# A change to a kernel

A Trainium2 kernel in raw Bass. Each change is traced through the code before it is run; then its result is given, and at the end why.

## The inputs

From the reference program:

~~~python
D_MODEL = 1024
BATCH = 1
SEQ = 512
DEPTH = 2
HEAD_DIM = 64
D_FF = 4 * D_MODEL
RMS_EPS = 1e-6
RWKV_HEADS = 8
RWKV_WIDTH = RWKV_HEADS * HEAD_DIM
RWKV_DECAY_LORA = 64
RWKV_A_LORA = 64
RWKV_GATE_LORA = 128
RWKV_GN_EPS = 6.4e-4
RWKV_SIZES = (RWKV_WIDTH, RWKV_WIDTH, RWKV_WIDTH, RWKV_DECAY_LORA, RWKV_A_LORA, RWKV_GATE_LORA)
RWKV_COLS = sum(RWKV_SIZES)
GDN_HEADS = 8
GDN_WIDTH = GDN_HEADS * HEAD_DIM
GDN_CONV = 4
GDN_CHUNK = 64
GDN_SIZES = (3 * GDN_WIDTH, GDN_HEADS, GDN_HEADS, GDN_WIDTH)
GDN_COLS = sum(GDN_SIZES)
EVEN_COLS = RWKV_COLS + GDN_COLS
EVEN_MIX_WIDTH = RWKV_WIDTH + GDN_WIDTH
DSA_HEADS = 8
DSA_KV_HEADS = 2
DSA_GROUP = DSA_HEADS // DSA_KV_HEADS
DSA_WIDTH = DSA_HEADS * HEAD_DIM
IDX_HEADS = 8
IDX_DIM = 64
DSA_TOPK_MAX = 256
DSA_Q_BLOCK = 128
MOBA_HEADS = 8
MOBA_WIDTH = MOBA_HEADS * HEAD_DIM
MOBA_BLOCK = 256
MOBA_TOPK = 3
MOBA_Q_BLOCK = 32
ODD_COLS = sum(ODD_SIZES)
ODD_MIX_WIDTH = DSA_WIDTH + MOBA_WIDTH
~~~

The reference program's inputs, by name, type and shape:

~~~text
x: float32 [1, 512, 1024]
norm1_g: float32 [2, 1024]
norm2_g: float32 [2, 1024]
mlp_w1: float32 [2, 1024, 4096]
mlp_w2: float32 [2, 4096, 1024]
ev_w_in: float32 [1, 1024, 3856]
ev_w_out: float32 [1, 1024, 1024]
rwkv_mu: float32 [1, 1792]
rwkv_w0: float32 [1, 512]
rwkv_w2: float32 [1, 64, 512]
rwkv_a0: float32 [1, 512]
rwkv_a2: float32 [1, 64, 512]
rwkv_g2: float32 [1, 128, 512]
rwkv_k_k: float32 [1, 512]
rwkv_k_a: float32 [1, 512]
rwkv_r_k: float32 [1, 8, 64]
rwkv_lnx_w: float32 [1, 512]
rwkv_lnx_b: float32 [1, 512]
gdn_conv_w: float32 [1, 4, 1536]
gdn_a_log: float32 [1, 8]
gdn_dt_bias: float32 [1, 8]
gdn_norm_w: float32 [1, 64]
od_w_in: float32 [1, 1024, 2888]
od_w_out: float32 [1, 1024, 1024]
dsa_q_norm: float32 [1, 64]
dsa_k_norm: float32 [1, 64]
idx_k_ln_w: float32 [1, 64]
idx_k_ln_b: float32 [1, 64]
moba_q_norm: float32 [1, 64]
moba_k_norm: float32 [1, 64]
~~~

## The kernel

This version passes the check below. Parts that the changes do not touch are left out, as marked.

~~~python
from contextlib import ExitStack, contextmanager
import numpy as np
import concourse.bass as bass
from concourse import mybir
F32 = mybir.dt.float32
F32R = mybir.dt.float32r
I32 = mybir.dt.int32
ALU = mybir.AluOpType
ACT = mybir.ActivationFunctionType
AX = mybir.AxisListType
P = 128
SEQ = 512
D = 1024
DFF = 4096
HD = 64
# ... lines 16 to 64 left out
def trunk_kernel(nc, a, out):
    ctx = ExitStack()
    with ctx:
        def sem(name):
            return ctx.enter_context(nc.semaphore(name))
# ... lines 70 to 80 left out
        def parts(name, a_, n, w):
            return ctx.enter_context(nc.sbuf_tensor(name, [P, a_, n, w], F32R))
        AH, AL, HL, HH = (parts(n_, 1, KT, W)[:, 0] for n_ in ("a_hi", "a_lo", "h_lo", "h_hi"))
        WHB, WLB = (ctx.enter_context(nc.sbuf_tensor(n_, [P, 2, KT * USLOT], F32R)) for n_ in ("w_hi", "w_lo"))
        ps = ctx.enter_context(nc.psum_tensor("ps", [P, 8, 512], F32))
        bank = [ps[:, i, :] for i in range(8)]
# ... lines 87 to 165 left out
        HALVES = (slice(0, HD), slice(HD, P))
# ... lines 167 to 185 left out
        VR, VG, KGT, KTOK, BTOK, QIR, QIG = ([by_head(home("even")), by_head(home("odd"))] for _ in range(7))
        EUP, EDN = (home("last", 2 * PAIRS * CW).rearrange("p (j q t) -> p j q t", j=PAIRS, q=2) for _ in range(2))
        X1R, UN, VN, OR, OSQ, OSQG = (by_head(home("odd")) for _ in range(6))
# ... lines 189 to 275 left out
        (f_grow, f_kt, f_vr, f_vg, f_btok, f_ktok, f_kk, f_bd, f_kd, f_mkv, f_ks, f_u, f_y,
         f_qs, f_sr, f_sg, f_or, f_og, f_tr, f_tg) = (sem(n) for n in (
             "f_grow f_kt f_vr f_vg f_btok f_ktok f_kk f_bd f_kd f_mkv f_ks f_u f_y "
             "f_qs f_sr f_sg f_or f_og f_tr f_tg").split())
        (e_diff, e_dn, e_up, e_ra, e_kb, e_gtri, e_dsub, e_dt, r_kt, r_vr, r_vg, r_btok, r_ktok,
         r_kk, r_lt, r_rbm, r_kd, r_mkv, r_x1, r_ks, r_u, r_y, r_rs, e_state, e_og, e_oc,
         e_sqg, e_sqr, e_var, e_ln, e_rstd, e_on, r_tr, r_tg) = (sem(n) for n in (
             "e_diff e_dn e_up e_ra e_kb e_gtri e_dsub e_dt r_kt r_vr r_vg r_btok r_ktok "
             "r_kk r_lt r_rbm r_kd r_mkv r_x1 r_ks r_u r_y r_rs e_state e_og e_oc "
# ... lines 285 to 417 left out
        def _(pe):
# ... lines 419 to 519 left out
            for c in range(4):
                for i, part in enumerate(HALVES):
# ... lines 522 to 533 left out
            for part in HALVES:
                for i, rows in enumerate(HALVES):
# ... lines 536 to 564 left out
            def head_products(s, b, lhs, span, done):
                two = span.rearrange("p (a n) -> p a n", a=2)
                for j in range(PAIRS):
                    for k, first in ((0, 0), (1, 0), (0, 1), (1, 1)):
                        p = k ^ first
                        part = HALVES[p]
                        at = j * W + s * P + k * HD
                        mm = pe.matmul(ps[HALVES[k], b + p, j * P:(j + 1) * P].rearrange("p (a t) -> p a t", a=2),
                                       lhs[part, j, toks(s, k)], two[part, :, at:at + HD], start=True, stop=True)
                mm.then_inc(done, 1)
            def both_halves(b, mats, vals, start):
                for h_ in range(NH):
                    j, q = h_ // 2, h_ % 2
                    for part in HALVES:
                        mm = pe.matmul(ps[part, b, h_ * HD:(h_ + 1) * HD], mats[part, j, q, :], vals[part, j, q, :],
                                       start=(start and h_ == 0), stop=True, skip_group_check=True)
                return mm
            def one_half(k, b, mats, vals):
                part = HALVES[k]
                for h_ in range(NH):
                    j, q = h_ // 2, h_ % 2
                    mm = pe.matmul(ps[part, b, h_ * HD:(h_ + 1) * HD], mats[part, j, q, :], vals[part, j, q, :],
                                   start=True, stop=True)
                return mm
            def by_state(s, k, col, lhs, state, b=4):
                for j in range(PAIRS):
                    for p in range(2):
                        mm = pe.matmul(ps[HALVES[k], b + p, col + j * HD:col + (j + 1) * HD],
                                       lhs[HALVES[p], j, toks(s, k)], state[HALVES[p], j, :], start=True, stop=True)
                return mm
            def here(x, s):
                return x[:, :, s * P:(s + 1) * P]
            def turned_inputs(s):
                pe.wait_ge(e_gtri, s + 1)
                if s > 0:
                    pe.wait_ge(r_mkv, s)
                pe.matmul(bank[2], HEADS2, GTRI.rearrange("p j q t -> p (j q t)"), start=True, stop=True)\
                  .then_inc(f_grow, 1)
                turn(3, here(GK, s), f_kt)
                if s > 0:
                    pe.wait_ge(inv_done, 2 * s)
                turn(0, here(V, s), f_vr)
                turn(1, here(GV, s), f_vg)
            def scaled_inputs(s):
                pe.wait_ge(e_dsub, s + 1)
                pe.wait_ge(e_kb, s + 1)
                turn(2, here(B, s), f_btok)
                pe.wait_ge(r_kt, s + 1)
                turn(3, here(K, s), f_ktok)
                pe.wait_ge(r_vr, s + 1)
                pe.wait_ge(r_vg, s + 1)
                head_products(s, 0, GK, QC_KC, f_kk)
            def lower_products(s):
                pe.wait_ge(e_ra, s + 1)
                pe.wait_ge(r_btok, s + 1)
                pe.wait_ge(r_ktok, s + 1)
                head_products(s, 2, B, AD_RD, f_bd)
            def key_products(s):
                pe.wait_ge(r_kk, s + 1)
                head_products(s, 0, K, AD_RD, f_kd)
            def key_values(s):
                pe.wait_ge(r_lt, s + 1)
                pe.wait_ge(r_rbm, s + 1)
                pe.wait_ge(r_kd, s + 1)
                pe.wait_ge(r_rk, s + 1)
                both_halves(2, MK, VR[s % 2], True).then_inc(f_mkv, 1)
            def below_blocks(s, lev):
                n = 2 * LAST * s + 2 * lev
                for g, (lt, ti) in enumerate(((LTR, TIR), (LTG, TIG))):
                    pe.wait_ge(inv_t, n + (2 if lev == 0 else g + 1))
                    both_halves(g, lt, ti, True).then_inc(inv_x, 1)
            def joined_blocks(s, lev):
                n = 2 * LAST * s + 2 * lev
                for g, (qi, xm) in enumerate(((QIR, XMR), (QIG, XMG))):
                    pe.wait_ge(inv_xm, n + g + 1)
                    if lev == 0:
                        pe.wait_ge(inv_q0, 2 * s + 2)
                    else:
                        pe.wait_ge(inv_q, 2 * (LAST - 1) * s + 2 * (lev - 1) + g + 1)
                    if lev < LAST - 1:
                        both_halves(g, qi[s % 2], xm, True).then_inc(inv_y, 1)
                    else:
                        both_halves(g, xm, qi[s % 2], True).then_inc(inv_y, 1)
            def state_reads(s, k):
                c = 2 * s + k
                pe.wait_ge(e_state, c + 1)
                if s == TT - 1:
                    by_state(s, k, 0, KK, SR)
                    by_state(s, k, 4 * HD, GK, SG).then_inc(f_ks, 1)
                    return
                for col, state, near, far in ((0, SR, KK, R), (4 * HD, SG, GK, GQ)):
                    for j in range(PAIRS):
                        for lhs, out_k in ((near, k), (far, 1 - k)):
                            for p in range(2):
                                mm = pe.matmul(ps[HALVES[out_k], 4 + p, col + j * HD:col + (j + 1) * HD],
                                               lhs[HALVES[p], j, toks(s, k)], state[HALVES[p], j, :],
                                               start=True, stop=True)
                                if col and j == PAIRS - 1 and p == 1:
                                    mm.then_inc(f_ks if out_k == k else f_qs, 1)
            def solved(s, k):
                c = 2 * s + k
                if k == 0 and s > 0:
                    pe.wait_ge(r_tr, s)
                    pe.wait_ge(r_tg, s)
# ... lines 669 to 674 stand in the diff
                    cols = slice(h_ * HD, (h_ + 1) * HD)
                    for b, half, mats, vals, done in ((6, k, QIR[s % 2], X1R, f_u), (7, 1 - k, QIG[s % 2], VG[s % 2], f_y)):
                        mm = pe.matmul(ps[HALVES[half], b, cols], mats[rows, j, q, :], vals[rows, j, q, :],
                                       start=True, stop=True)
                        if h_ == NH - 1:
                            mm.then_inc(done, 1)
            def state_sums(s, k, reads_above=True):
                c, part = 2 * s + k, HALVES[k]
                if reads_above:
                    pe.wait_ge(r_rs, c + 1)
                def outer(b, lhs, rhs, start):
                    for j in range(PAIRS):
                        for p in range(2):
                            mm = pe.matmul(ps[HALVES[p], b, j * HD:(j + 1) * HD], lhs[part, j, p, :],
                                           rhs[part, j, p, :], start=(start and j == 0), stop=True,
                                           skip_group_check=True)
                    return mm
                outer(4, KTOK[s % 2], VR[s % 2], True)
                pe.wait_ge(r_u, c + 1)
                outer(4, BTOK[s % 2], UN, False).then_inc(f_sr, 1)
                pe.wait_ge(r_y, c + 1)
                outer(5, KGT[s % 2], VN, True).then_inc(f_sg, 1)
            def half_added(k, b, mats, vals):
                part = HALVES[k]
                for h_ in range(NH):
                    j, q = h_ // 2, h_ % 2
                    mm = pe.matmul(ps[part, b, h_ * HD:(h_ + 1) * HD], mats[part, j, q, :], vals[part, j, q, :],
                                   start=False, stop=True, skip_group_check=True)
                return mm
            def last_reads(s, k):
                by_state(s, k, 0, R, SR, SPARE[k])
                by_state(s, k, 4 * HD, GQ, SG, SPARE[k]).then_inc(f_qs, 1)
# ... lines 707 to 715 stand in the diff
                pe.wait_ge(masked, 3 * (s + 1))
                both_halves(6, RK[s], VR[s % 2], True)
                both_halves(6, RBM[s], UN, False).then_inc(f_or, 1)
                both_halves(7, GRK[s], VN, True).then_inc(f_og, 1)
            def turned_out(s):
                pe.wait_ge(e_on, 2 * s + 1)
                turn(6, OR.rearrange("p j q v -> p j (q v)"), f_tr)
                pe.wait_ge(e_on, 2 * s + 2)
                turn(7, OG.rearrange("p j q v -> p j (q v)"), f_tg)
            for s in range(TT):
                m, behind = s - 1, s > 0
                turned_inputs(s)
                if behind:
                    state_reads(m, 0)
                if s > 1:
                    turned_out(s - 2)
                scaled_inputs(s)
                if behind:
                    solved(m, 0)
                lower_products(s)
                if behind:
                    state_sums(m, 0)
                key_products(s)
                if behind:
                    state_reads(m, 1)
                key_values(s)
                below_blocks(s, 0)
                if behind:
                    solved(m, 1)
                joined_blocks(s, 0)
                if behind:
                    state_sums(m, 1)
                    chunk_out(m)
                for lev in range(1, LAST - 1):
                    below_blocks(s, lev)
                    joined_blocks(s, lev)
                below_blocks(s, LAST - 1)
                if s == TT - 1:
                    pe.wait_ge(r_mkv, TT)
                    state_reads(s, 0)
                    last_reads(s, 0)
                    turned_out(m)
                joined_blocks(s, LAST - 1)
            s = TT - 1
            pe.wait_ge(r_rs, 2 * s + 1)
            pe.wait_ge(masked, 3 * TT)
            both_halves(LAST_OR, RK[s], VR[s % 2], True)
            pe.wait_ge(r_tr, s)
            pe.wait_ge(r_tg, s)
            pe.wait_ge(inv_done, 2 * s + 2)
            last_chunk(s, 0)
            state_sums(s, 0, False)
            half_added(0, LAST_OR, RBM[s], UN)
            state_reads(s, 1)
            last_reads(s, 1)
            last_chunk(s, 1)
            pe.wait_ge(r_u, 2 * s + 2)
            half_added(1, LAST_OR, RBM[s], UN).then_inc(f_or, 1)
            one_half(0, 7, GRK[s], VN)
            pe.wait_ge(r_y, 2 * s + 2)
            one_half(1, 7, GRK[s], VN).then_inc(f_og, 1)
            keep_busy(bank[3], 5)
            pe.wait_ge(e_on, 2 * s + 1)
            turn(7, OG.rearrange("p j q v -> p j (q v)"), f_tg)
            pe.wait_ge(e_on, 2 * s + 2)
            turn(6, OR.rearrange("p j q v -> p j (q v)"), f_tr)
            keep_busy(bank[3], 1)
            pe.wait_ge(e_state, 2 * TT)
            pe.wait_ge(r_tr, TT)
            pe.wait_ge(r_tg, TT)
            pe.wait_ge(bank_read, Q0)
            pe.sem_inc(bank_filled, Q0)
            def split_unit(u, q, xh, xl, dyn_u=0, dyn_q=0, waits=None, ks=tuple(range(KT))):
                pe.wait_ge(lo_ready, dyn_u + (u + 1))
                for b in range(2):
                    cols = slice(b * P, (b + 1) * P)
                    products(take(q + b, dyn_q)[:, :],
                             [(k, w_high(u)[:, k, cols], w_low(u)[:, k, cols], xh[:, k, :], xl[:, k, :])
                              for k in ks], waits if b == 0 else None).then_inc(bank_filled, 1)
            def half_tile(o, half, wh, wl, xh, xl, waits=None, between=None):
                x_cols = columns_of(half)
                for k in range(KT):
                    if waits is not None:
                        pe.wait_ge(h_hi, waits + k + 1)
                    pe.matmul(o[:, x_cols], wh[:, k, :], xh[:, k, x_cols], start=(k == 0), stop=False)
                    pe.matmul(o[:, x_cols], wl[:, k, :], xh[:, k, x_cols], start=False, stop=False)
                if between is not None:
                    between()
                for k in range(KT):
                    if waits is not None:
                        pe.wait_ge(h_lo, waits + k + 1)
                    mm = pe.matmul(o[:, x_cols], wh[:, k, :], xl[:, k, x_cols], start=False, stop=(k == KT - 1))
                return mm
            def turned_tiles(half, tiles_):
                for b in tiles_:
                    k = 4 * half + b
                    pe.wait_ge(bank_read, 48 + q_m2[1] + max(k, 3) + 1)
                    if half == 1 and b == 0:
                        pe.wait_ge(fin_act, TT)
                    for i in range(TT):
                        mm = pe.transpose(bank[(q_m2[1] + i) % 8][:, b * P:(b + 1) * P],
                                          XT[:, k, i * P:(i + 1) * P], IDENT)
                        if b == 3:
                            mm.then_inc(fin_turned, 1)
            def by_halves():
                u0 = u_mlp[0] + 6
                for half in range(2):
                    for v, (wh, wl) in enumerate(((w_high(u0), w_low(u0)), (packed_in(AH), packed_in(AL)))):
                        if half == 0:
                            pe.wait_ge(lo_ready, 24 + (u0 + v + 1))
                        for b in range(2):
                            q = q_m2[0] + 4 + 2 * v + b
                            o = take(q, 48) if half == 0 else bank[q % 8]
                            if half == 1:
                                pe.wait_ge(cols_added, 2 * v + b + 1)
                            cols = slice(b * P, (b + 1) * P)
                            sums = (lambda: half_sums(0)) if half == 1 and v == 0 and b == 0 else None
                            half_tile(o, half, wh[:, :, cols], wl[:, :, cols], HH, HL, between=sums)\
                                .then_inc(half_filled if half == 0 else bank_filled, 1)
            def mlp(l):
                def quarter(i, first):
                    for v in range(first, 4):
                        split_unit(u_mlp[l] + v, q_m1[l] + 2 * v, AH, AL, i * 8, i * 16)
                    hidden = (lambda k: pe.wait_ge(h1_hi, i * 8 + (32 * l + k + 1)),
                              lambda k: pe.wait_ge(h1_ready, i * 8 + (32 * l + 4 + k + 1)))
                    for v in range(4):
                        split_unit(u_mlp[l] + 4 + v, q_m2[l] + 2 * v, HH, HL, i * 8, i * 16,
                                   hidden if v == 0 else None)
                n, u = 2 * l + 1, u_mlp[l]
                pe.wait_ge(lo_ready, u + 1)
                sums, tile0, tile1 = take(q_norm[n]), take(q_m1[l]), take(q_m1[l] + 1)
                for k in range(KT):
                    pe.wait_ge(h_hi, split_to(n) + k + 1)
                    for b, o in enumerate((tile0, tile1)):
                        cols = slice(b * P, (b + 1) * P)
                        pe.matmul(o[:, :], w_high(u)[:, k, cols], AH[:, k, :], start=(k == 0), stop=False)
                        pe.matmul(o[:, :], w_low(u)[:, k, cols], AH[:, k, :], start=False, stop=False)
                pe.wait_ge(sq_sum, sums_to(n + 1))
                pe.matmul(sums[:, :], ONES, SQ[n][:, 0, :], start=True, stop=True).then_inc(bank_filled, 1)
                for b, o in enumerate((tile0, tile1)):
                    cols = slice(b * P, (b + 1) * P)
                    for k in range(KT):
                        pe.wait_ge(h_lo, split_to(n) + k + 1)
# ... lines 859 to 1026 left out
        def _(act):
# ... lines 1028 to 1036 left out
            def norm(n, ready, between=lambda k: None):
                for k in range(KT):
                    act.wait_ge(bank_read, ready + k + 1)
                    act.activation(SQ[n][:, k, :], XT[:, k, :], ACT.Square).then_inc(squares, 1)
                    act.activation(AH[:, k, :], XT[:, k, :], ACT.Copy,
# ... lines 1042 to 1049 left out
            def weight_hi(u, dyn=0, q_done=None, dyn_q=0):
# ... lines 1051 to 1054 left out
                act.activation(w_high(u)[:, :, 0:w], RAW[:, u % 2, :, 0:w], ACT.Copy).then_inc(hi_ready, 1)
            def spare_hi():
# ... lines 1057 to 1059 left out
                act.activation(packed_in(AH), RAW[:, u % 2, :, 0:UW], ACT.Copy).then_inc(hi_ready, 1)
            def h_split(half):
                cols = columns_of(half)
                for k in range(KT):
                    act.wait_ge(h_ready, half * KT + k + 1)
                    act.activation(HH[:, k, cols], SQ[2][:, k, cols], ACT.Copy).then_inc(h_hi, 1)
# ... lines 1066 to 1085 left out
            def tile_hi(u):
# ... lines 1087 to 1090 left out
                act.activation(PWH[:, tile_slot(u), :, 0:w], PRAW[:, u % 2, :, 0:w], ACT.Copy).then_inc(pw_hi, 1)
# ... lines 1092 to 1109 left out
            for k in range(KT):
                act.wait_ge(p_filled, pq["x"] + k + 1)
                act.activation(PH[:, k, :], bank[(pq["x"] + k) % 8], ACT.Copy, scale=pc("norm1", k)).then_inc(p_hi, 1)
# ... lines 1113 to 1125 left out
            for x in range(len(tiles)):
# ... lines 1127 to 1149 left out
                if x == 7:
                    for c in range(4):
                        q = pq["g"] + c
                        act.wait_ge(p_filled, q + 1)
                        act.activation(G[:, c, :], bank[q % 8], ACT.Copy).then_inc(p_read[1], 1)
# ... lines 1155 to 1157 left out
                if x == 15:
# ... lines 1159 to 1161 left out
                    for p, part in enumerate(HALVES):
# ... lines 1163 to 1191 left out
            def flat4(x):
                return x.rearrange("p j q t -> p (j q t)")
            def row_exp(s):
                act.wait_ge(e_dsub, s + 1)
                act.activation(flat4(DT), flat4(DT), ACT.Exp).then_inc(e_dt, 1)
                if s > 1:
                    turned_out(s - 2)
            def token_rows(s):
                if s == 0:
                    row_exp(s)
                act.wait_ge(f_vr, s + 1)
                act.activation(flat4(VR[s % 2]), bank[0], ACT.Copy).then_inc(r_vr, 1)
                act.wait_ge(f_vg, s + 1)
                act.activation(flat4(VG[s % 2]), bank[1], ACT.Copy).then_inc(r_vg, 1)
                if s > 0:
                    row_exp(s)
                act.wait_ge(f_btok, s + 1)
                act.activation(flat4(BTOK[s % 2]), bank[2], ACT.Copy).then_inc(r_btok, 1)
                act.wait_ge(f_ktok, s + 1)
                act.activation(flat4(KTOK[s % 2]), bank[3], ACT.Copy).then_inc(r_ktok, 1)
            def product_of(b, w):
                return ps[:, b:b + 2, :].rearrange("p q (j w t) -> p j q w t", j=PAIRS, w=2)[:, :, :, w, :]
            def lower_rows(s):
                act.wait_ge(f_bd, s + 1)
                act.activation(LTR, product_of(2, 0), ACT.Copy, scale=-1.0).then_inc(r_lt, 1)
                act.activation(RBM[s], product_of(2, 1), ACT.Copy).then_inc(r_rbm, 1)
            def key_values(s):
                act.wait_ge(r_kd, s + 1)
                act.activation(RK[s], product_of(0, 1), ACT.Copy).then_inc(r_rk, 1)
                act.wait_ge(f_mkv, s + 1)
                act.activation(MKV[s], by_head(bank[2]), ACT.Copy).then_inc(r_mkv, 1)
            def solved(s, k):
                c, part = 2 * s + k, HALVES[k]
                act.wait_ge(f_qs, c + 1)
                act.activation(RQ[part, :, :], ps[HALVES[1 - k], 4:6, :], ACT.Copy).then_inc(r_rs, 1)
                act.wait_ge(f_u, c + 1)
                act.activation(flat4(UN)[part, :], ps[part, 6, :], ACT.Copy, scale=-1.0).then_inc(r_u, 1)
                act.wait_ge(f_y, c + 1)
                act.activation(flat4(VN)[part, :], ps[HALVES[1 - k], 7, :], ACT.Copy).then_inc(r_y, 1)
            def every_other(x, lev):
                return x.rearrange("p (n u b) -> p n u b", u=2, b=2 << lev)[:, :, 0, :]
            def below_blocks(s, lev):
                for g, xm in enumerate((XMR, XMG)):
                    act.wait_ge(inv_x, 2 * LAST * s + 2 * lev + g + 1)
                    if s == lev == 0:
                        act.activation(flat4(xm), bank[g], ACT.Copy).then_inc(inv_xm, 1)
                    else:
                        act.activation(every_other(flat4(xm), lev), every_other(bank[g], lev), ACT.Copy)\
                           .then_inc(inv_xm, 1)
            def out_squares(s):
                act.wait_ge(e_og, s + 1)
                act.activation(OSQG, by_head(bank[7]), ACT.Square).then_inc(e_sqg, 1)
                act.wait_ge(e_oc, s + 1)
                act.activation(OSQ, by_head(bank[6]), ACT.Square).then_inc(e_sqr, 1)
            def out_rms(s):
                act.wait_ge(e_var, 2 * s + 1)
                act.activation(RSTD[:, 0:NH], VAR[:, 0:NH], ACT.Ln, bias=GN_EPS, scale=1.0 / HD).then_inc(e_ln, 1)
                act.wait_ge(e_var, 2 * s + 2)
                act.activation(RSTD[:, NH:2 * NH], VAR[:, NH:2 * NH], ACT.Ln, bias=RMS_EPS, scale=1.0 / HD)\
                   .then_inc(e_ln, 1)
                act.wait_ge(e_ln, 2 * s + 2)
                act.activation(RSTD, RSTD, ACT.Exp, scale=-0.5).then_inc(e_rstd, 1)
            def turned_out(s):
                rows = slice(s * P, (s + 1) * P)
                act.wait_ge(f_tr, s + 1)
                for j in range(4):
                    last = act.activation(R[:, j, rows], bank[6][:, j * P:(j + 1) * P], ACT.Identity,
                                          bias=pc("lnx_b", j), scale=pc("lnx_w", j))
                last.then_inc(r_tr, 1)
                act.wait_ge(f_tg, s + 1)
                act.activation(GQ[:, :, rows], bank[7].rearrange("p (j t) -> p j t", j=4),
                               ACT.Copy, scale=pc2(GDNN)).then_inc(r_tg, 1)
            def last_out_of_state(k):
                c, part = 2 * TT - 2 + k, HALVES[k]
                act.wait_ge(f_qs, c + 1)
                act.activation(RQ[part, :, :], ps[part, SPARE[k]:SPARE[k] + 2, :], ACT.Copy).then_inc(r_rs, 1)
            def last_solved(k):
                c, part = 2 * TT - 2 + k, HALVES[k]
                act.wait_ge(f_u, c + 1)
                act.activation(flat4(UN)[part, :], ps[part, 6, :], ACT.Copy, scale=-1.0).then_inc(r_u, 1)
                if k == 1:
# ... lines 1273 to 1279 stand in the diff
                act.wait_ge(e_oc, TT)
                act.activation(OSQ, by_head(bank[LAST_OR]), ACT.Square).then_inc(e_sqr, 1)
                act.wait_ge(e_og, TT)
                act.activation(OSQG, by_head(bank[7]), ACT.Square).then_inc(e_sqg, 1)
            decays(0)
            for c in range(4):
                act.wait_ge(p_read[0], p_reads(pq["Z"] + c))
                act.activation(Z[:, c, :], Z[:, c, :], ACT.Silu).then_inc(conv_used, 1)
            act.activation(SPARE_EXP, ONES[:, 0:4], ACT.Exp)
            for s in range(TT):
                m, behind = s - 1, s > 0
                token_rows(s)
                if behind:
                    solved(m, 0)
                lower_rows(s)
                key_values(s)
                below_blocks(s, 0)
                if behind:
                    solved(m, 1)
                if s < TT - 1:
                    decays(s + 1)
                below_blocks(s, 1)
                below_blocks(s, 2)
                if s == TT - 1:
                    out_squares(m)
                below_blocks(s, 3)
                if s == TT - 1:
                    out_rms(m)
                elif behind:
                    out_squares(m)
                below_blocks(s, 4)
                if s == TT - 1:
                    last_out_of_state(0)
                    turned_out(m)
                elif behind:
                    out_rms(m)
            last_solved(0)
            act.activation(UNUSED, ONES[:, 0:4], ACT.Ln)
            last_solved(1)
            weight_hi(0)
            last_squares()
            out_rms(TT - 1)
            def norm_and_weights(l, n):
                def between(k):
                    if k % 2 == 1:
                        weight_hi(u_out[l] + k // 2 + 2, q_done=q_out[l] + k)
                norm(n, q_out[l], between)
            def mlp(l):
                def quarter(i, units):
                    for v in range(8):
                        if v < 4:
                            for b in (2 * v, 2 * v + 1):
                                sq = SQT[:, b % 4, :]
                                act.wait_ge(bank_read, i * 16 + (q_m1[l] + b + 1))
                                act.activation(sq, sq, ACT.Square).then_inc(h1_sq, 1)
                                act.wait_ge(h1_sq, i * 8 + (32 * l + b + 1))
                                act.activation(HH[:, b, :], sq, ACT.Copy).then_inc(h1_hi, 1)
                        if v < units:
                            weight_hi(u_mlp[l] + 2 + v, i * 64, q_m1[l] + 2 * v + 1, i * 16)
                with act.Fori(0, 3) as i:
                    quarter(i, 8)
                quarter(3, 5 if l == 0 else 6)
            for k in MIXED:
                act.wait_ge(mix_ready, 2 * TT - 1 if k >= 4 else 2 * TT)
                act.activation(HH[:, k, :], (R if k < 4 else GQ)[:, k % 4, :], ACT.Copy).then_inc(mix_hi, 1)
            weight_hi(1)
            norm_and_weights(0, 1)
            mlp(0)
            spare_hi()
            for k in range(4):
                act.wait_ge(bank_read, q_norm[2] - 8 + k + 1)
                act.activation(SQ[2][:, k, :], XT[:, k, :], ACT.Square).then_inc(squares, 1)
            weight_hi(u_ikv, q_done=q_norm[2] - 5)
            half_square(0, 4)
            half_square(0, 5)
            act.activation(UNUSED, ONES[:, 0:4], ACT.Ln)
            half_square(0, 6)
            half_square(0, 7)
            half_rms(0)
            half_square(1, 4)
# ... lines 1360 to 1366 left out
            def evacuate(q, tile):
                filled(q)
                act.activation(L1[:, tile, :], src(q)[:, :], ACT.Copy).then_inc(bank_read, 1)
            def value_rows(v):
                filled(q_v[v])
                for i in range(2):
                    vin = src(q_v[v])[:, i * VIW:i * VIW + P].rearrange("p (g d) -> p g d", g=2)
                    act.activation(VALL[:, 2 * v + i, 0:512].rearrange("p (g r d) -> p g r d", g=2, r=4),
                                   vin.unsqueeze(2).broadcast_to([P, 2, 4, HD]), ACT.Copy)
                act.activation(IW[:, 2 * v:2 * v + 2, :],
                               src(q_v[v])[:, 0:2 * VIW].rearrange("p (i c) -> p i c", i=2)[:, :, P:VIW],
                               ACT.Copy, scale=float(NH) ** -0.5).then_inc(bank_read, 1)
# ... lines 1379 to 1389 left out
            def mv(v):
                for i in range(TT):
                    q = q_mv[v * TT + i]
                    filled(q)
                    act.activation(VALL[:, i, 512 + v * UW:512 + (v + 1) * UW],
                                   src(q)[:, 0:UW], ACT.Copy).then_inc(bank_read, 1)
# ... lines 1396 to 1458 left out
            def out_turned(n):
# ... lines 1460 to 1464 left out
                act.activation(PT[b % 2][0][:, 0:i + 1, rows],
                               bank[4][:, 0:wdt].rearrange("p (s t) -> p s t", t=P),
                               ACT.Copy).then_inc(at_pt[0], 1)
            def sums_out(b):
# ... lines 1469 to 1471 left out
                act.activation(RB, bank[SUMS][:, :], ACT.Copy).then_inc(at_rb, 1)
            def mixed(b):
                act.wait_ge(at_pv, b + 1)
                act.activation(HH[:, b, :], PV[b % 2], ACT.Copy).then_inc(mix_hi, 1)
# ... lines 1476 to 1490 left out
            for i in range(TT):
                act.wait_ge(fin_turned, i + 1)
                act.activation(OUTT[:, i, 0:512], src(q_m2[1] + i)[:, :], ACT.Copy).then_inc(fin_act, 1)
            for i in (0, 2):
                act.wait_ge(fin_turned, TT + i + 1)
                act.activation(OUTT[:, i, 512:D], src(q_m2[1] + i)[:, :], ACT.Copy).then_inc(fin_act, 1)
# ... lines 1497 to 1499 left out
        def _(dve):
# ... lines 1501 to 1660 left out
            def product_of(b, w):
                return ps[:, b:b + 2, :].rearrange("p q (j w t) -> p j q w t", j=PAIRS, w=2)[:, :, :, w, :]
            def state_read(part, col):
                return ps[part, 4:6, col:col + 4 * HD].rearrange("p q (j v) -> p j q v", j=PAIRS)
# ... lines 1665 to 1690 left out
            def lower_products(s):
                dve.wait_ge(r_kk, s + 1)
                dve.wait_ge(inv_eye, 2 * s + 1)
                dve.copy_predicated(QIG[s % 2], blocks(MERGE[:, 0, :]), LTG).then_inc(inv_q0, 1)
                dve.wait_ge(r_lt, s + 1)
                dve.wait_ge(inv_eye, 2 * s + 2)
                dve.copy_predicated(QIR[s % 2], blocks(MERGE[:, 0, :]), LTR).then_inc(inv_q0, 1)
# ... lines 1698 to 1702 left out
            def flat4(x):
                return x.rearrange("p j q t -> p (j q t)")
            def first_inverse(s):
                for g, (ti, qi) in enumerate(((TIG, QIG), (TIR, QIR))):
                    dve.wait_ge(inv_q0, 2 * s + g + 1)
                    dve.transpose(flat4(ti), flat4(qi[s % 2])).then_inc(inv_t, 1)
            def joined_blocks(s, lev):
                n = 2 * LAST * s + 2 * lev
                inner = lev < LAST - 1
                for g, x in enumerate((TIR, TIG) if inner else (QIR[s % 2], QIG[s % 2])):
                    dve.wait_ge(inv_y, n + g + 1)
                    u, b = int(not inner), 2 << lev
                    new, made = (y.rearrange("p (h n u b) -> p h n u b", h=NH, u=2, b=b)[:, :, :, u, :]
                                 for y in (flat4(x), bank[g]))
# ... lines 1717 to 1719 left out
                if inner:
                    for g, (ti, qi) in enumerate(((TIR, QIR), (TIG, QIG))):
                        dve.wait_ge(inv_t, n + 2 + g + 1)
                        dve.transpose(flat4(qi[s % 2]), flat4(ti)).then_inc(inv_q, 1)
            def state_reads(s, k):
                c, part = 2 * s + k, HALVES[k]
                dve.wait_ge(f_ks, c + 1)
                dve.wait_ge(r_mkv, s + 1)
                dve.tensor_tensor(X1R[part], state_read(part, 0), MKV[s][part], add).then_inc(r_x1, 1)
                reads = state_read(part, 4 * HD)
                t.link(dve.tensor_tensor(reads, reads, per_head(EG, s, part=part), mul))
                dve.tensor_tensor(VG[s % 2][part], VG[s % 2][part], reads, sub).then_inc(r_ks, 1)
            def solved(s, k):
                c, part = 2 * s + k, HALVES[k]
                dve.wait_ge(f_qs, c + 1)
                t.link(dve.tensor_tensor(SG, SG, per_state(ESTATE, c), mul))
            def state_sums(s, k):
                c = 2 * s + k
                dve.wait_ge(f_sr, c + 1)
                t.link(dve.tensor_tensor(SR, SR, ps[:, 4, 0:4 * HD].rearrange("p (j v) -> p j v", j=PAIRS), add))
                dve.tensor_tensor(SR, SR, per_state(FSTATE, c), mul)
                dve.wait_ge(f_sg, c + 1)
                dve.tensor_tensor(SG, SG, ps[:, 5, 0:4 * HD].rearrange("p (j v) -> p j v", j=PAIRS), add)\
# ... lines 1743 to 2001 left out
            for g, rows in enumerate(HALVES):
                for half in HALVES:
# ... lines 2004 to 2063 left out
        def _(pool):
# ... lines 2065 to 2118 left out
            t.link(pool.tensor_scalar(QSCALE[HALVES[1], :], QSCALE[HALVES[1], :], slope(0, 0) / slope(0, 1), None, mul))
# ... lines 2120 to 2122 left out
            for part in HALVES:
# ... lines 2124 to 2143 left out
            def eyes(s):
                if s == 0:
                    pool.wait_ge(p_filled, PQ)
                if s > 1:
                    pool.wait_ge(f_y, 2 * s - 2)
                for qi in (QIG, QIR):
# ... lines 2150 to 2250 left out
~~~

## The check

Each version is built for the chip and then run in the instruction-level simulator with its race detector on. The run must end, and the outputs must be finite and agree with the reference within bounds. A version can fail by a data race, a semaphore race, a deadlock, NaN or inf, wrong values, a read of memory that it has not written, or a refusal by the build. The simulator fills memory that was never written with NaN and refuses most reads of bytes that still belong to an earlier tile.

## Change 1, to the kernel above

~~~diff
--- before.py
+++ after.py
@@ -669,6 +669,8 @@
                 pe.wait_ge(inv_done, 2 * s + 2)
                 pe.wait_ge(r_x1, c + 1)
                 pe.wait_ge(r_ks, c + 1)
+                solve_in_turn(s, k)
+            def solve_in_turn(s, k):
                 rows = HALVES[k]
                 for h_ in range(NH):
                     j, q = h_ // 2, h_ % 2
@@ -707,9 +709,8 @@
             def last_chunk(s, k):
                 c = 2 * s + k
                 pe.wait_ge(r_x1, c + 1)
-                one_half(k, 6, QIR[s % 2], X1R).then_inc(f_u, 1)
                 pe.wait_ge(r_ks, c + 1)
-                one_half(k, 7, QIG[s % 2], VG[s % 2]).then_inc(f_y, 1)
+                solve_in_turn(s, k)
             def chunk_out(s):
                 pe.wait_ge(r_u, 2 * s + 2)
                 pe.wait_ge(r_y, 2 * s + 2)
@@ -1273,7 +1274,7 @@
                     act.wait_ge(f_qs, c + 1)
                     act.activation(RQ[part, :, 0:256], ps[part, SPARE[k]:SPARE[k] + 2, 0:256], ACT.Copy).then_inc(r_rss, 1)
                 act.wait_ge(f_y, c + 1)
-                act.activation(flat4(VN)[part, :], ps[part, 7, :], ACT.Copy).then_inc(r_y, 1)
+                act.activation(flat4(VN)[part, :], ps[HALVES[1 - k], 7, :], ACT.Copy).then_inc(r_y, 1)
                 if k == 1:
                     act.activation(RQ[part, :, 256:512], ps[part, SPARE[k]:SPARE[k] + 2, 256:512], ACT.Copy).then_inc(r_rs, 1)
             def last_squares():
~~~

### Trace

1. The hunks, in order.
   - Hunk 1 splits the loop of PE `solved` into `solve_in_turn(s, k)`, called after the same waits. It touches banks 6 and 7, `f_u` and `f_y`.
   - Hunk 2 makes `last_chunk` wait on `r_x1` and `r_ks` and then call `solve_in_turn`. Two `one_half` calls, into banks 6 and 7, go.
   - Hunk 3 moves ACT's read of bank 7 in `last_solved` from `ps[part, 7, :]` to `ps[HALVES[1 - k], 7, :]`. The output is still `flat4(VN)[part, :]`, with `r_y`.

2. Names and the ordinary path. `solve_in_turn` uses `s`, `k`, `HALVES`, `QIR`, `X1R`, `QIG`, `VG`, `f_u` and `f_y`, none of them local to `solved`. `last_chunk` runs after both functions are defined. `solved(m, k)` issues the same matmuls behind the same waits, so hunk 1 changes nothing there.

3. Counts and shapes in the tail, where `s` = 3. At `h_` = 7 each bank's matmul increments its semaphore once. Chunk 0 brings `f_u` and `f_y` to 7 and chunk 1 brings them to 8, as the removed `one_half(...).then_inc` calls did. Each output is 64 partitions by 64 columns, with the eight `cols` filling 512 columns. The second output starts at partition 64 or 0, a legal column tile.

4. Does the later start of bank 6 close a cycle? `f_u` now also follows `r_ks`. In DVE's `state_reads`, `r_x1` and `r_ks` come from successive instructions, waiting on `f_ks` and `r_mkv`. PE's `f_ks` comes from `state_reads(s, k)`, issued before `last_chunk(s, k)`. Nothing there waits on `f_u`, so the printed lines show no cycle. DVE's tail order is left out.

5. Chunk 0, `k` = 0. Bank 6 gets partitions 0-63 and bank 7 gets partitions 64-127. `pe.wait_ge(r_tr, s)` and `pe.wait_ge(r_tg, s)` stand before `last_chunk(s, 0)`, so ACT has finished with both banks from `turned_out(2)`. ACT waits for `f_y` at 7 and reads `HALVES[1]` of bank 7, which is the half written. `state_sums(s, 0, False)` then has `pe.wait_ge(r_y, c + 1)`, with `c` = 6, so that read is over before PE goes on. This chunk agrees with itself.

6. Chunk 1, `k` = 1. Bank 6 gets partitions 64-127 and bank 7 gets partitions 0-63. ACT waits for `f_y` at 8 and reads `HALVES[0]` of bank 7, again the half written. The write itself is safe: bank 7's lower half has no outstanding reader, since its earlier reads end before `r_tg` 3.

7. What does PE write next in bank 7? After `last_chunk(s, 1)` it runs:
   - `pe.wait_ge(r_u, 2 * s + 2)`
   - `half_added(1, LAST_OR, RBM[s], UN).then_inc(f_or, 1)`
   - `one_half(0, 7, GRK[s], VN)`
   - `pe.wait_ge(r_y, 2 * s + 2)`
   - `one_half(1, 7, GRK[s], VN).then_inc(f_og, 1)`

   The first `one_half` writes partitions 0-63 of bank 7, all 512 columns, with `start=True`. Before the change chunk 1's result sat in partitions 64-127, whose overwrite stands behind `r_y` 8. Now it sits in partitions 0-63, whose overwrite stands before that wait.

8. Does `r_u` at 8 order ACT's read? In `last_solved(1)` ACT first copies bank 6 into `UN` and increments `r_u`. Then `if k == 1:` it waits for `f_qs` and copies 256 columns into `RQ`; only then does it wait for `f_y` and read bank 7. So `r_u` 8 arrives before the read, with a whole activation between. The read's completion is signalled by `r_y`, which PE has not yet waited for. Nothing orders the read against the matmuls of `one_half(0, 7, ...)`.

9. Size of the window. Between `r_u` 8 and the overwrite PE has the eight small matmuls of `half_added`. ACT has the `RQ` copy and then the 512-column read. PE can therefore write the same bytes before or during the read. The Trainium skill's PSUM page says two engines on one bank and quadrant at once collide, with wrong data for the reader. Besides the collision, `VN`'s upper half could receive products of `GRK`.

10. Remaining places. `one_half(0, 7, ...)` reads `VN` partitions 0-63, written at `r_y` 7, so its operand is ordered. `state_sums(s, 0, False)` reads only that lower half. The final `one_half(1, 7, ...)` writes partitions 64-127, read last at `r_y` 7, and remains safe.

11. Weighing. Steps 2 to 6 close. Steps 7 and 8 leave a write after read on bank 7, partitions 0-63, with no ordering on any schedule; wrong values would only be its consequence. The forecast is that the race detector reports PE's `one_half(0, 7, GRK[s], VN)` against ACT's read into `VN`.

Verdict before the run: it fails with a data race (chance of passing: 4 in 100).

### Result

The version failed with a data race.

~~~text
PsumBankConflict: PSUM bank conflict (core 0): PE WRITE(ps) and the earlier Activation READ(ps) both use PSUM bank 7, partitions 0-31, and nothing orders them: the earlier instruction is Activation instruction #265 and engine PE is only synchronized with Activation instructions through #263.
Prior Instruction I-9344 : ACT Activation wait:S[f_y]>=8 out=[dt.float32@lower_set+1821864:[[28224, 64], [1, 512]]] in=[dt.float32@ps_set+3584:[[4096, 64], [1, 512]], 0, 1, 0] func=ActivationFunctionType.Copy  update:S[r_y]++1
Current Instruction I-3922 :  PE Matmult out=[dt.float32@ps_set+3584:[[4096, 64], [1, 64]]] in=[dt.float32@lower_set+15528:[[28224, 64], [1, 64]], dt.float32@upper_set+4480:[[24776, 64], [1, 64]]] start_tensor_calc=True stop_tensor_calc=True tile_size=(64, 64) tile_position=(0, 0) 
~~~

## Trying a fix

Step 8 found this. Activation #265 is the bank 7 read that waits for `f_y` 8 and raises `r_y`; PE is synchronized only through #263, yet `one_half(0, 7, GRK[s], VN)` overwrites partitions 0-31. That overwrite needs the `r_y` wait before it.

~~~diff
--- before.py
+++ after.py
@@ -773,6 +773,6 @@
             pe.wait_ge(r_u, 2 * s + 2)
             half_added(1, LAST_OR, RBM[s], UN).then_inc(f_or, 1)
+            pe.wait_ge(r_y, 2 * s + 2)
             one_half(0, 7, GRK[s], VN)
-            pe.wait_ge(r_y, 2 * s + 2)
             one_half(1, 7, GRK[s], VN).then_inc(f_og, 1)
             keep_busy(bank[3], 5)
~~~

With `r_y` at 8 before both `one_half` calls, ACT's read of partitions 0-63 ends before PE overwrites them. No count changes. ACT's `r_y` needs `f_qs` and `f_y`, both raised by PE before the moved wait, so no cycle appears. Partitions 64-127 were already released by `r_y` 7. The remaining risk is a second fault in left-out lines that the first one hid; the printed readers of both banks agree. Chance of passing: 93 in 100.

The patched version passed the check.

The run confirms that the build, the race detector and the values accept the moved wait together with all three hunks; the patched version was not run on a chip, and no hunk was tested alone. The patch cures the fault and keeps the whole change. Its price is that `one_half(0, 7, ...)`, which before the change could run beside ACT's read of the other half of bank 7, now waits until ACT's read has ended. The printed lines show no other place to mend.

## Why change 1 failed

An increment from one engine does not cover what that engine does later: `r_u` ends ACT's copy of bank 6, not its later read of bank 7. Before the change chunk 1 used partitions 64-127, overwritten only by `one_half(1, 7, ...)`, behind `r_y`.

The deciding rule is on the PSUM page of the Trainium skill: order two engines by bank and quadrant. On a chip, overlap there raises `PSUM_COLLISION` and mostly gives the reader wrong data.

The trace in hindsight. The forecast was right, and by the right cause; steps 7 and 8 decided it.

Step 8's "256 columns" is short: the `RQ` copy takes 256 columns from each of the two banks in `SPARE[k]:SPARE[k] + 2`, 512 in all, which leaves the argument as it is. Step 4's "successive instructions" passes over the multiplication of `reads` that stands between the instructions for `r_x1` and `r_ks`. Step 2's "none of them local to `solved`" is wrong for `s` and `k`, which are its parameters; `solve_in_turn` takes both as its own, so the name check still holds.

Step 4 rested partly on DVE's left-out tail; the patched version keeps hunk 2's later bank 6 start and passes, which settles that doubt in the simulator.

To carry over. When a change moves a product to the other partition half of a PSUM bank, recheck which later access from another engine first touches that half, and whether the wait before it covers the reader's own completion increment, or one on a later compute instruction of the same engine, and not only an earlier one.
